# Transformer block with attention, state-space mixer and routed mixture of experts

A Trainium2 kernel in Tile, and a series of changes to it. Each change is traced through the code, then its result is given.

The kernel runs 256 tokens of width 2048 through an attention and state-space front half, a residual sum with normalisation, and a 32-expert mixture with a final normalisation. Experts are taken two at a time in 16 pairs: TensorE gathers up to 64 tokens per expert by one-hot matmuls into `xg`, runs gate, up and down products from weight tiles streamed by SyncE DMA through a ring of SBUF slots, and `combine` adds the weighted results to `acc`. VectorE and ScalarE evacuate PSUM, whose eight banks are shared out by tag: three `acc`, two `s`, two `t` and one `o`. A dynamic loop of at most seven blocks serves experts with more than 64 tokens. Tiles of one tag share slots, and each access is ordered after the conflicting accesses that the code places before it.

## The inputs

The reference program's inputs, by name, type and shape:

~~~text
x: float32 [1, 256, 2048]
positions: int32 [1, 256]
w_in: float32 [1, 2048, 4928]
cmp_k_pe: float32 [1, 32, 64]
cmp_k_w1: float32 [1, 2048, 256]
cmp_k_b1: float32 [1, 256]
cmp_k_w2: float32 [1, 256, 64]
cmp_v_pe: float32 [1, 32, 64]
cmp_v_w1: float32 [1, 2048, 256]
cmp_v_b1: float32 [1, 256]
cmp_v_w2: float32 [1, 256, 64]
conv_w: float32 [1, 4, 1, 2048]
conv_b: float32 [1, 2048]
dt_bias: float32 [1, 16]
a_log: float32 [1, 16]
d_skip: float32 [1, 16]
ssm_norm_w: float32 [1, 1024]
w_out: float32 [1, 2048, 2048]
ln1_g: float32 [1, 2048]
ln1_b: float32 [1, 2048]
w_router_group: float32 [1, 2048, 4]
b_router_group: float32 [1, 4]
w_router_expert: float32 [1, 2048, 32]
b_router_expert: float32 [1, 32]
w_gate: float32 [1, 32, 2048, 512]
w_up: float32 [1, 32, 2048, 512]
w_down: float32 [1, 32, 512, 2048]
ln2_g: float32 [1, 2048]
ln2_b: float32 [1, 2048]
~~~

## The kernel

This version passes the check below. Parts that the changes do not touch are left out, as marked.

~~~python
import math
from contextlib import ExitStack
import numpy as np
import concourse.bass as bass
import concourse.tile as tile
from concourse import mybir
from concourse._compat import with_exitstack
F32 = mybir.dt.float32
F32R = mybir.dt.float32r
BF16 = mybir.dt.bfloat16
I32 = mybir.dt.int32
AF = mybir.ActivationFunctionType
OP = mybir.AluOpType
X = mybir.AxisListType.X
PSUM = bass.MemoryType.PSUM
P = 128
T = 256
D = 2048
KT = D // P
NEG = -1.0e30
ALPHA = 2.0 ** 0.25
EPS = 1e-5
TINY = float(np.finfo(np.float32).tiny)
INV_FREQ = (np.float32(500000.0) ** (-np.arange(0, 16, 2, dtype=np.float32) / np.float32(16))).astype(np.float32)
# ... lines 25 to 27 left out
MAGIC = 12582912.0
NE = 32
CAP = 64
FE = 512
NBLK = 7
RAW = (0, 1, 2, 3)
SPLIT = ((4, 5), (6, 7), (8, 9))
XT_HI, XT_LO = (10, 11), (12, 13)
QS = (14, 15)
KS = 16
YN_HI, YN_LO = 17, 18
XBC = (19, 20)
XTOK = (19, 20)
EARLY, CMP = 16, 19
CW1 = ((14, 15), (17, 18))
KHL, QHL = 20, (17, 20)
DXS, U2, ZS = 14, 15, 16
YS_HI, YS_LO = 10, 11
ACC = (12, 13)
HP = (10, 11)
RT = 19
XGS = 19
RING = (20, 14, 16, 15, 21, 22, 23, 17, 18, 0, 1, 2, 3, 8, 9, 4, 5, 6, 7) + ACC
WORK = 23
def bcast_rows(ap, n=P):
    return bass.AP(tensor=ap.tensor, offset=ap.offset, ap=[[0, n]] + [list(d) for d in ap.ap])
@with_exitstack
def block_kernel(ctx: ExitStack, tc: tile.TileContext, I: dict, out: bass.AP):
    nc = tc.nc
    pe, dve, act, pool = nc.tensor, nc.vector, nc.scalar, nc.gpsimd
    consts = ctx.enter_context(tc.tile_pool(name="consts", bufs=1))
    big = ctx.enter_context(tc.tile_pool(name="big", bufs=1))
    ps = ctx.enter_context(tc.tile_pool(name="ps", bufs=1, space=PSUM))
    ctx.enter_context(tc.manual_schedule())
    BANKS = {"acc": 3, "s": 2, "t": 2, "o": 1}
    def bank(tag, name, dt=F32):
        return ps.tile([P, 512], dt, name=name, tag=tag, bufs=BANKS[tag])
    extra = {}
    def slot(i, name, dt=F32):
        if i > 20:
            return extra[0].tile([P, 2048], dt, name=name, tag=f"s{i}")
        return big.tile([P, 2048], dt, name=name, tag=f"s{i}")
    def f(ap):
        return ap.bitcast(F32)
    w_in, w_out = I["w_in"][0], I["w_out"][0]
    x_tok = [slot(XTOK[a], f"xtok{a}") for a in range(2)]
    def load_x(c):
        for a in range(2):
            nc.sync.dma_start(x_tok[a][:, c * 512:(c + 1) * 512], I["x"][0][a * P:(a + 1) * P, c * 512:(c + 1) * 512])
    early = slot(EARLY, "early")
    w_gd = early[:, :KT * 64].rearrange("p (k c) -> p k c", c=64)
    ident = consts.tile([P, P], F32, name="ident")
# ... lines 80 to 83 left out
    fr = fctx.enter_context(tc.tile_pool(name="front", bufs=1))
    wk = fctx.enter_context(tc.tile_pool(name="fwork", bufs=2))
# ... lines 86 to 89 left out
    pos_i = fr.tile([P, 2], I32, name="pos_i")
    nc.scalar.dma_start(pos_i, I["positions"][0].rearrange("(a p) -> p a", p=P))
    posc_i = fr.tile([16, 1], I32, name="posc_i")
# ... lines 93 to 95 left out
    dtb = fr.tile([P, 16], F32, name="dtb")
    nega = fr.tile([P, 16], F32, name="nega")
    dsk = fr.tile([P, 16], F32, name="dsk")
    cw2v = fr.tile([P, 2, 64], F32, name="cw2v")
# ... lines 100 to 103 left out
    def load_gd(c):
        r = slice(512 * c, 512 * (c + 1))
        nc.sync.dma_start(w_gd[:, 4 * c:4 * c + 4, 0:48], w_in[r, 1792:1840].rearrange("(k p) c -> p k c", p=P))
        nc.sync.dma_start(w_gd[:, 4 * c:4 * c + 4, 48:64], w_in[r, 4912:4928].rearrange("(k p) c -> p k c", p=P))
    def load_small():
        for n, r in rows:
            a = I[n]
            nc.gpsimd.dma_start(prm[off[n]:off[n] + r, :], bass.AP(tensor=a.tensor, offset=a.offset, ap=[[P, r], [1, P]]))
        nc.gpsimd.dma_start(dtb, bcast_rows(I["dt_bias"][0]))
        nc.gpsimd.dma_start(nega, bcast_rows(I["a_log"][0]))
    def load_small2():
        for j, n in enumerate(("ln1_g", "ln1_b")):
            nc.sync.dma_start(prm2[16 * j:16 * j + 16, :], I[n][0].rearrange("(k p) -> k p", p=P))
            nc.sync.dma_start(ln1[:, j], I[n][0].rearrange("(p k) -> p k", p=P))
        nc.sync.dma_start(cw2v, I["cmp_v_w2"][0].rearrange("(k p) c -> p k c", p=P))
        nc.sync.dma_start(dsk, bcast_rows(I["d_skip"][0]))
    identb = fr.tile([P, P], BF16, name="identb")
    identr = fr.tile([P, P], F32R, name="identr")
    maskb = fr.tile([P, P], BF16, name="maskb")
# ... lines 123 to 130 left out
    tri = fr.tile([P, T], F32, name="tri")
# ... lines 132 to 134 left out
    cm01 = fr.tile([P, 2, 16], F32, name="cm01")
# ... lines 136 to 138 left out
    blockm = fr.tile([P, 8], F32, name="blockm")
# ... lines 140 to 156 left out
    ones = consts.tile([P, P], F32, name="ones")
    dve.memset(ones, 1.0)
    onesb = consts.tile([P, P], BF16, name="onesb")
    dve.memset(onesb, 1.0)
    strictb = consts.tile([P, P], BF16, name="strictb")
# ... lines 162 to 164 left out
    epsc = consts.tile([P, 1], F32, name="epsc")
    dve.memset(epsc, EPS)
    slots = consts.tile([P, P], F32, name="slots")
    pool.iota(slots, pattern=[[1, P]], base=1, channel_multiplier=0, allow_small_or_imprecise_dtypes=True)
    desc = consts.tile([P, NE], F32, name="desc")
    pool.iota(desc, pattern=[[-1, NE]], base=NE, channel_multiplier=0, allow_small_or_imprecise_dtypes=True)
    bi = consts.tile([P, 8], F32, name="bi")
    pool.iota(bi, pattern=[[1, 8]], base=0, channel_multiplier=0, allow_small_or_imprecise_dtypes=True)
    ln1 = consts.tile([P, 2, KT], F32, name="ln1")
    dve.tensor_copy(identb, ident)
    dve.tensor_copy(identr, ident)
    cmneg = fr.tile([P, 2, 16], F32, name="cmneg")
    dve.tensor_scalar(cmneg, cm01, -1.0, -NEG, op0=OP.add, op1=OP.mult)
    ohr = fr.tile([64, 16], F32R, name="ohr")
# ... lines 179 to 183 left out
    NP = len(pieces)
    raws, splits = {}, {}
    def load(i):
        if i >= NP:
            return
        n, c0, w, k4 = pieces[i]
        src = w_out if n[0] == "o" else w_in
        cols = 256 if n == "a" else 512
        t = slot(RAW[i % 4], f"raw{i}").rearrange("p (k c) -> p k c", k=4)[:, :, :cols]
        nc.sync.dma_start(t, src[k4 * 512:(k4 + 1) * 512, c0:c0 + cols].rearrange("(k p) c -> p k c", p=P))
        raws[i] = t
# ... lines 195 to 218 left out
    def x_t(c):
        for a in range(2):
            pt = bank("t", "p_xt")
            for k in range(4):
                pe.transpose(pt[:, k * P:(k + 1) * P], x_tok[a][:, (4 * c + k) * P:(4 * c + k + 1) * P], ident)
            ptv = pt.rearrange("p (k t) -> p k t", k=4)
            k0 = 4 * (c % 2)
            hi = xh[c // 2][:, k0:k0 + 4, a * P:(a + 1) * P]
            act.copy(hi, ptv)
            dve.tensor_tensor(xl[c // 2][:, k0:k0 + 4, a * P:(a + 1) * P], ptv, f(hi), op=OP.subtract)
    cw1 = []
    def load_cw1(j):
        kv, h = j // 2, j % 2
        src = I["cmp_k_w1" if kv == 0 else "cmp_v_w1"][0].rearrange("(k p) c -> p k c", p=P)
        if h == 0:
            cw1.append([slot(s, "cw1").rearrange("p (k c) -> p k c", c=256) for s in CW1[kv]])
        nc.sync.dma_start(cw1[kv][h], src[:, 8 * h:8 * h + 8])
    pcol = fr.tile([P, 156], F32, name="pcol")
    cs = fr.tile([P, 2, 2, 8], F32, name="cs")
    csc = fr.tile([16, 1, 2, 8], F32, name="csc")
    def params():
        p_prm = bank("t", "p_prm")
        pe.transpose(p_prm[:, :124], prm, ident[:124, :124])
        dve.tensor_copy(pcol[:, :124], p_prm[:, :124])
    def params2():
        p_prm = bank("t", "p_prm2")
        pe.transpose(p_prm[:, :32], prm2, ident[:32, :32])
        dve.tensor_copy(pcol[:, 124:156], p_prm[:, :32])
    def rope_table(tab, pos, n, cols, name):
        pf = fr.tile([n, cols, 1], F32, name=name + "_pf")
        dve.tensor_copy(pf[:, :, 0], pos)
        ang = wk.tile([n, cols, 2, 8], F32, name=name + "_ang", tag="qrt")
        for j in range(8):
            dve.tensor_scalar(ang[:, :, :, j], pf.to_broadcast([n, cols, 2]), float(INV_FREQ[j]), None, op0=OP.mult)
        k = wk.tile([n, cols, 2, 8], F32, name=name + "_k", tag="qrs")
# ... lines 254 to 263 left out
        act.activation(tab, ang, AF.Sin)
    def rope(dst, src, cos, sin, tmp):
        x1, x2 = src[..., 0:8], src[..., 8:16]
        dve.tensor_mul(tmp[..., 0:8], x2, sin)
        dve.tensor_mul(tmp[..., 8:16], x1, sin)
        dve.tensor_mul(dst[..., 0:8], x1, cos)
        dve.tensor_mul(dst[..., 8:16], x2, cos)
        dve.tensor_sub(dst[..., 0:8], dst[..., 0:8], tmp[..., 0:8])
        dve.tensor_add(dst[..., 8:16], dst[..., 8:16], tmp[..., 8:16])
    pacc = {}
    yh, yl = {}, {}
    def xk(tl, kt):
        return tl[kt // 8][:, kt % 8]
# ... lines 277 to 321 left out
    def half_done(i, n, last):
        split(i + 2, 1)
        if last and i < NP - 1:
            evac(n, 0, pacc[n][0])
        for fn, args in mid.get(i, []):
            fn(*args)
    cmp_ = {}
    gates = fr.tile([P, 2, 16, 3], F32, name="gates")
    dt = fr.tile([P, 2, 16], F32, name="dt")
    v_sb = fr.tile([P, 2, 2, P], F32, name="v_sb")
# ... lines 332 to 335 left out
    stats = consts.tile([P, 2, 8, 6], F32, name="stats")
# ... lines 337 to 348 left out
    def evac_q(n, a, pq):
# ... lines 350 to 352 left out
        qr = wk.tile([P, 8, 64], F32, name="qr", tag="w2")
        act.activation(qr, p, AF.Copy, scale=0.125)
        tmp = wk.tile([P, 8, 16], F32, name="qrt")
        src = wk.tile([P, 8, 16], F32, name="qrs")
# ... lines 357 to 359 left out
    def split_q(n, a):
        qr, qh = qrs.pop((n, a)), qhl[n][:, a]
        act.copy(qh[:, :, 0], qr)
        dve.tensor_tensor(qh[:, :, 1], qr, f(qh[:, :, 0]), op=OP.subtract)
    def evac(n, a, pb):
# ... lines 365 to 372 left out
        elif n == "kv":
# ... lines 374 to 377 left out
            kr = wk.tile([P, 2, 2, 64], F32, name="kr", tag="w2")
            act.copy(kr, pk)
            dve.tensor_copy(v_sb[:, a], p[:, :, 1, :])
            tmp = wk.tile([P, 2, 2, 16], F32, name="krt", tag="qrt")
# ... lines 382 to 409 left out
    def final_sums(cut, a, p):
        h = cut.start // 256
        v = acc[a][:, 1536 + cut.start:1536 + cut.stop]
        dve.tensor_add(v, v, p)
        if h == 1 and a == 0:
            for b in range(2):
                sums_t(3, b, (0, 1))
        dve.bn_stats(stats[:, a, 6 + h], v)
    dta = fr.tile([P, 2, 16], F32, name="dta")
    nacs = fr.tile([P, 2, 16], F32, name="nacs")
    acr = fr.tile([64, T], F32R, name="acr")
    def gates_dt():
# ... lines 422 to 425 left out
        dneg = fr.tile([P, 2, 16], F32, name="dneg")
# ... lines 427 to 436 left out
    def decay_sums():
# ... lines 438 to 446 left out
        zero = wk.tile([64, T], F32, name="zero", tag="w1")
# ... lines 448 to 452 left out
    kcr = fr.tile([P, 2, 2, 16], F32R, name="kcr")
# ... lines 454 to 471 left out
    def cmp_hidden():
# ... lines 473 to 480 left out
        hs = wk.tile([P, 256], F32, name="hs", tag="w1")
        act.copy(hs, ph)
        cmp_[1] = hs
    def cmp_gelu():
# ... lines 485 to 489 left out
        for kv in range(2):
            b0 = off["cmp_k_b1" if kv == 0 else "cmp_v_b1"]
            ht = fr.tile([P, 2, 2, 16], F32, name=f"hidT{kv}")
# ... lines 493 to 497 left out
    def cmp_keys():
# ... lines 499 to 505 left out
        tmpc = fr.tile([16, 2, 16], F32, name="kct")
# ... lines 507 to 510 left out
    def cmp_keys_t():
        kc2 = cmp_[2]
        pkt = bank("t", "p_kct")[:, :32].rearrange("p (g c) -> p g c", g=2)
        for g in range(2):
            pe.transpose(pkt[:, g], kc2[:, g].rearrange("p u d -> p (u d)"), ident[:16, :16])
        dve.tensor_copy(kcr[:, :, 0], pkt)
        dve.tensor_tensor(kcr[:, :, 1], pkt, f(kcr[:, :, 0]), op=OP.subtract)
    vcb, pcT = {}, {}
    def cmp_values_rep(g):
        vcb["rep"] = wk.tile([P, 2, 8, 16], F32, name="rep", tag="w1")
        dve.tensor_copy(vcb["rep"], hidT[1][:, :, g, None, :].to_broadcast([P, 2, 8, 16]))
    def cmp_values(g):
        rep = vcb.pop("rep")
        vcb[g] = fr.tile([P, 8, 64], F32, name=f"vcb{g}")
        pvc = bank("t", "p_vc")[:, :64]
        for m in range(2):
            pe.matmul(pvc, rep[:, m].rearrange("p r c -> p (r c)"), cw2v[:, m], start=(m == 0), stop=(m == 1))
        dve.tensor_tensor(vcb[g], pvc[:, None, :].to_broadcast([P, 8, 64]),
                          blockm[:, :, None].to_broadcast([P, 8, 64]), op=OP.mult)
    ks_ = {}
    qs = {}
    def keys_t(a):
        if a == 0:
            ks_[0] = slot(KS, "kst", F32R).rearrange("p (h y g t) -> p h y g t", h=2, y=2, g=2)
        for h in range(2):
            pt = bank("t", "p_kt", F32R)
            for j in range(4):
                pe.transpose(pt[:, j * P:(j + 1) * P], khl[0][:, a, h, j].rearrange("p u d -> p (u d)"), identr)
            (act.copy if h else dve.tensor_copy)(
                ks_[0][:, h, :, :, a * P:(a + 1) * P], f(pt).rearrange("p (y g t) -> p y g t", y=2, g=2))
# ... lines 541 to 550 left out
    def cmp_scores(g):
        for a in range(2):
# ... lines 553 to 556 left out
            sc = wk.tile([P, 8, 16], F32, name="sc")
# ... lines 558 to 560 left out
    def cmp_softmax(g, a):
        sc = scs[g, a]
        mx = wk.tile([P, 8], F32, name="scm")
# ... lines 564 to 567 left out
        sm = wk.tile([P, 8], F32, name="scs")
# ... lines 569 to 574 left out
    def cmp_probs_t(g):
        pt = bank("t", "p_pct")
        for a in range(2):
            pe.transpose(pt[:, a * P:(a + 1) * P], scs[g, a].rearrange("p h c -> p (h c)"), ident)
        pcT[g] = fr.tile([P, T], F32, name="pcT")
        act.copy(pcT[g], pt[:, :T])
    PR, PT = {}, {}
    def scores(h):
        g, hh = h // 8, h % 8
        pr = wk.tile([P, 2, 2, T], F32, name="pr")
        nm = wk.tile([P, 2, 2], F32, name="nm")
        sm = wk.tile([P, 2, 2], F32, name="sm")
# ... lines 587 to 604 left out
    def probs_t(h):
        pr = PR.pop(h)
        PT[h] = wk.tile([P, 2, 384], F32, name="pT")
        for y in range(2):
            pt = bank("t", "p_pt")[:, :384]
            pe.transpose(pt[:, 0:P], pr[:, 0, y, 0:P], ident)
            pe.transpose(pt[:, P:2 * P], pr[:, 1, y, 0:P], ident)
            pe.transpose(pt[:, 2 * P:3 * P], pr[:, 1, y, P:2 * P], ident)
            (act.copy if y else dve.tensor_copy)(PT[h][:, y], pt)
# ... lines 614 to 631 left out
    def xbc_silu(h):
        v = xbc[h].rearrange("p c t -> p (c t)")
        act.activation(v, v, AF.Silu)
    def xs_t(j, a):
        if j == 0 and a == 0:
            ssm["dxs"] = slot(DXS, "dxs").rearrange("p (a h d) -> p a h d", a=2, d=64)
        pt = bank("t", "p_xs")
        for i in range(4):
            pe.transpose(pt[:, i * P:(i + 1) * P], xbc[0][:, 4 * j + i, a * P:(a + 1) * P], ident)
        dve.tensor_tensor(ssm["dxs"][:, a, 8 * j:8 * j + 8], pt.rearrange("p (h d) -> p h d", d=64),
                          dt[:, a, 8 * j:8 * j + 8, None].to_broadcast([P, 8, 64]), op=OP.mult)
    def decays(i):
        g = i // 2
        if i % 2 == 0:
# ... lines 646 to 648 left out
            cbm = wk.tile([P, 384], F32, name="cbm", tag="pT")
# ... lines 650 to 656 left out
        dc = wk.tile([P, 2, 384], F32, name="dc", tag="pr")
# ... lines 658 to 680 left out
    def z_silu(h):
        z = zs_[0][:, 4 * h:4 * h + 4].rearrange("p c t -> p (c t)")
        act.activation(z, z, AF.Silu)
    def gate_z(g):
        u = ssm["u2"][:, 2 * g:2 * g + 2]
        dve.tensor_mul(u, u, zs_[0][:, 2 * g:2 * g + 2])
    def norm_squares(g):
        u2 = ssm["u2"]
        if g == 0:
            yh["1"] = slot(YS_HI, "ys_hi", F32R).rearrange("p (c t) -> p c t", t=T)
            yl["1"] = slot(YS_LO, "ys_lo", F32R).rearrange("p (c t) -> p c t", t=T)
        ssm["sq", g] = wk.tile([P, 2, T], F32, name="sq", tag="w2")
        act.activation(ssm["sq", g], u2[:, 2 * g:2 * g + 2], AF.Square)
    def norm_var(g):
        sq = ssm.pop(("sq", g))
        pv = bank("t", "p_var")[:, :T]
        for n in range(2):
            pe.matmul(pv, ones, sq[:, n], start=(n == 0), stop=(n == 1))
        rs = wk.tile([P, T], F32, name="rs", tag="w1")
        act.activation(rs, pv, AF.Sqrt, scale=1.0 / 256.0, bias=epsc)
        ssm["rs", g] = rs
    def group_norm(g):
        u2 = ssm["u2"]
        rs = ssm.pop(("rs", g))
        dve.reciprocal(rs, rs)
        nw0 = off["ssm_norm_w"]
        for i in (2 * g, 2 * g + 1):
            dve.scalar_tensor_tensor(u2[:, i], u2[:, i], pcol[:, nw0 + i:nw0 + i + 1], rs, op0=OP.mult, op1=OP.mult)
    def norm_split(g):
        s = slice(2 * g, 2 * g + 2)
        act.copy(yh["1"][:, s], ssm["u2"][:, s])
        dve.tensor_tensor(yl["1"][:, s], ssm["u2"][:, s], f(yh["1"][:, s]), op=OP.subtract)
    def reload_x():
        for a in range(2):
            acc[a] = slot(ACC[a], f"acc{a}")
            nc.sync.dma_start(acc[a], I["x"][0][a * P:(a + 1) * P])
# ... lines 717 to 730 left out
    def router_weights():
        tmp = wk.tile([P, KT, 36], F32, name="rtt", tag="pr")
        dve.tensor_add(rt["sel"], ident[:, 0:36], ident[:, 64:100])
        pool.tensor_tensor(tmp, rt["w"], pcol[:, 140:156, None].to_broadcast([P, KT, 36]), op=OP.mult)
        dve.tensor_reduce(rt["bw"][:, 1], tmp.rearrange("p k c -> p c k"), axis=X, op=OP.add)
        pool.tensor_tensor(rt["w"], rt["w"], pcol[:, 124:140, None].to_broadcast([P, KT, 36]), op=OP.mult)
        dve.tensor_reduce(rt["bw"][:, 0], rt["w"].rearrange("p k c -> p c k"), axis=X, op=OP.add)
    def router_sums():
        pw = bank("t", "p_rw")[:, :72]
        pe.matmul(pw, ones, rt["bw"].rearrange("p v c -> p (v c)"), start=True, stop=True)
        dve.tensor_scalar(rt["cw"][:, 0], pw[:, :36], -1.0, None, op0=OP.mult)
        dve.tensor_tensor(rt["cw"][:, 1], pw[:, 36:], rt["b"], op=OP.add)
    def sums_t(c, a, ks=(0, 1, 2, 3)):
        pt = bank("t", "p_at")
        for k in ks:
            pe.transpose(pt[:, k * P:(k + 1) * P], acc[a][:, c * 512 + k * P:c * 512 + (k + 1) * P], ident)
        s = slice(ks[0], ks[-1] + 1)
        act.copy(rt["at"][a][:, s], pt.rearrange("p (k t) -> p k t", k=4)[:, s])
    def router(c, a, ks):
        for k in ks:
            pe.matmul(rt["lg"][:, a], rt["at"][a][:, k], rt["w"][:, 4 * c + k], start=False, stop=(k == 3),
                      skip_group_check=True)
    def router_t(c):
        if c == 0:
            rt["lt"] = bank("s", "p_lt")[:, :T]
        for k2, a, u in [(k2, a, u) for k2 in (0, 2) for a in range(2) for u in range(2)]:
            k = k2 + u
            pe.matmul(rt["lt"][64 * u:64 * u + 36, a * P:(a + 1) * P], rt["w"][:, 4 * c + k], rt["at"][a][:, k],
                      start=(c == 0 and k < 2 and a == 0), stop=(c == 2 and k > 1), skip_group_check=True)
    def router_back():
        lt = rt["lts"]
        dve.memset(lt, 0.0)
        for u in range(2):
            r = slice(64 * u, 64 * u + 36)
            (act.copy if u else dve.tensor_copy)(lt[r], rt["lt"][r])
    def router_sum():
        rt["lg"] = bank("s", "p_lg")[:, :72].rearrange("p (a c) -> p a c", a=2)
        for a in range(2):
            pe.matmul(rt["lg"][:, a], rt["lts"][:, a * P:(a + 1) * P], rt["sel"], start=(a == 0), stop=False,
                      skip_group_check=True)
    fill, mid = {}, {}
    def at_mid(i, fn, *args):
        mid.setdefault(i, []).append((fn, args))
    def at_piece(i, fn, *args):
        fill.setdefault(i, []).append((fn, args))
    at_mid(0, x_t, 2)
    at_mid(1, x_t, 3)
# ... lines 778 to 845 left out
    at_mid(55, router_sum)
    wgate, wup, wdown = I["w_gate"][0], I["w_up"][0], I["w_down"][0]
    LASTP = NE // 2 - 1
    DOWN = [(c, 512 * c, 512) for c in range(4)]
    DOWN_LAST = [(c // 2, 256 * c, 256) for c in range(8)]
    GU = [(k, 4) for k in range(0, KT, 4)], [(k, 2) for k in range(0, KT, 2)]
    items = []
    for pr in range(NE // 2):
        gu = [(nm, src, 2 * pr + u, q) for nm, src in (("g", wgate), ("u", wup)) for q in GU[pr == LASTP] for u in range(2)]
        dn = [("d", wdown, 2 * pr + u, (lo, w)) for c, lo, w in (DOWN_LAST if pr == LASTP else DOWN) for u in range(2)]
        items += gu[:14] + dn[:5] + gu[14:] + dn[5:] if pr == 0 else gu + dn
        if pr == LASTP - 2:
            items.append(("row", None, -1, None))
    ring = {"next": 0, "tiles": {}, "free": list(RING)}
    def second(i):
        return items[i][2] == 2 * LASTP + 1
    def ring_load(n=1):
        for i in range(ring["next"], min(ring["next"] + n, len(items))):
            nm, src, e, q = items[i]
            if second(i):
                at, t = ring["open"]
            else:
                at = ring["free"].pop(0)
                t = slot(at, "w" + nm)
                ring["open"] = at, t
            ring["next"] = i + 1
            ring["tiles"][nm, e, q] = t, at
            if nm == "row":
                for j, n in enumerate(("ln2_g", "ln2_b")):
                    nc.sync.dma_start(t[4 * j:4 * j + 4, :512], I[n][0].rearrange("(c d) -> c d", c=4))
                continue
            if e // 2 == LASTP:
                t = t[:, 1024 * (e % 2):1024 * (e % 2) + 1024]
            if nm == "d":
                lo, w = q
                t = t.rearrange("p (f d) -> p f d", f=4)
                nc.sync.dma_start(t, src[e].rearrange("(p f) d -> p f d", p=P)[:, :, lo:lo + w])
            else:
                nc.sync.dma_start(t, src[e].rearrange("(p k) f -> p (k f)", p=P)[:, q[0] * FE:(q[0] + q[1]) * FE])
                t = t.rearrange("p (k f) -> p k f", f=FE)
            ring["tiles"][nm, e, q] = t, at
    def ring_take(*key):
        t, at = ring["tiles"].pop(key)
        shared = any(o == at for _, o in ring["tiles"].values())
        if at not in ACC and at != WORK and not shared:
            ring["free"].append(at)
        return t
    def ring_fill():
        while ring["next"] < len(items) and (ring["free"] or second(ring["next"])):
            ring_load()
    x_t(0)
# ... lines 897 to 900 left out
    for i in range(NP):
        split(i + 2, 0)
        mm(i)
        for fn, args in fill.get(i, []):
            fn(*args)
        if i == 44:
            ring_load(3)
        if i == 48:
            fctx.close()
            extra[0] = ctx.enter_context(tc.tile_pool(name="extra", bufs=1))
            mo = ctx.enter_context(tc.tile_pool(name="moe", bufs=1))
            mw = ctx.enter_context(tc.tile_pool(name="mwork", bufs=1))
            gb1 = mo.tile([8, 512], F32, name="gb1", tag="gb1")
            for j, n in enumerate(("ln1_g", "ln1_b")):
                nc.sync.dma_start(gb1[4 * j:4 * j + 4], I[n][0].rearrange("(c d) -> c d", c=4))
            descf = mo.tile([P, NE], F32, name="descf")
            dve.tensor_scalar(descf, desc, 1.0 / 64.0, None, op0=OP.mult)
            ring_load(6)
    ring_load(len(RING) - 11)
    hpm = {a: slot(HP[a], f"hp{a}").rearrange("p (k q) -> p k q", q=P) for a in range(2)}
    def norm_stats(st, name):
        mv = mo.tile([P, 2, 2], F32, name="mv" + name)
        for a in range(2):
            dve.bn_aggr(mv[:, a], st[:, a])
        rstd = mo.tile([P, 2], F32, name="rstd" + name)
        act.activation(rstd, mv[:, :, 1], AF.Sqrt, bias=epsc)
        dve.reciprocal(rstd, rstd)
        nmr = mo.tile([P, 2], F32, name="nmr" + name)
        return mv[:, :, 0], rstd, nmr
    lg = mo.tile([P, 2, 36], F32, name="lg")
    sums_t(3, 0, (2, 3))
# ... lines 932 to 935 left out
    alid = mo.tile([8, 8], F32, name="alid")
    dve.tensor_scalar(alid, ident[:8, :8], ALPHA, None, op0=OP.mult)
    for a in range(2):
        router(3, a, (2, 3))
    hv = [hpm[a].rearrange("p k q -> p q k") for a in range(2)]
    av = [acc[a].rearrange("p (q k) -> p q k", k=KT) for a in range(2)]
    for a in range(2):
        dve.scalar_tensor_tensor(lg[:, a], rt["cw"][:, 0], mean[:, a:a + 1], rt["lg"][:, a], op0=OP.mult, op1=OP.add)
    for a in range(2):
        dve.scalar_tensor_tensor(lg[:, a], lg[:, a], rstd[:, a:a + 1], rt["cw"][:, 1], op0=OP.mult, op1=OP.add)
    dve.scalar_tensor_tensor(nmr, mean, -1.0, rstd, op0=OP.mult, op1=OP.mult)
    for c in range(4):
        for a in range(2):
            act.activation(hv[a][:, :, 4 * c:4 * c + 4], av[a][:, :, 4 * c:4 * c + 4], AF.Identity,
                           scale=rstd[:, a:a + 1], bias=nmr[:, a:a + 1])
    RES = {}
    def res_rows(j, tag="acc"):
        RES[j] = bank(tag, "p_row")
        pe.matmul(RES[j], alid[:, j:j + 1].to_broadcast([8, P]), gb1, start=True, stop=True)
    FIRST = (0, 1)
    for j in FIRST:
        res_rows(j)
    def residual(j, a):
        c = j % 4
        v = acc[a][:, 512 * c:512 * c + 512]
        if j < 4:
            t = v if c in FIRST else bank("acc", "p_rt")
            dve.tensor_tensor(t.rearrange("p (q k) -> p q k", k=KT), hv[a][:, 32 * c:32 * c + 32],
                              RES[j].rearrange("p (q k) -> p q k", k=KT), op=OP.mult)
            if c not in FIRST:
                dve.tensor_add(v, v, t)
        else:
            dve.tensor_tensor(v, v, RES[j], op=OP.add)
    def small_t(name, shape, dt_=F32):
        return mo.tile([P] + list(shape), dt_, name=name)
# ... lines 971 to 979 left out
    for a in range(2):
        dve.scalar_tensor_tensor(el[:, a].rearrange("p (g e) -> p g e", g=4), key4[:, a, :, None].to_broadcast([P, 4, 8]),
                                 NEG, lg[:, a, 4:36].rearrange("p (g e) -> p g e", g=4), op0=OP.mult, op1=OP.add)
    top = small_t("top", [2, 8])
    key = small_t("key", [2, NE])
# ... lines 985 to 990 left out
    for a in range(2):
        dve.scalar_tensor_tensor(key[:, a], el[:, a], top[:, a, 1:2], key[:, a], op0=OP.is_gt, op1=OP.add)
    for a in range(2):
        dve.max(topk[:, a], key[:, a])
# ... lines 995 to 1002 left out
    R = small_t("R", [2, NE])
    dve.scalar_tensor_tensor(R, prk[:, 0:2], 1.0, Mb, op0=OP.add, op1=OP.mult)
    SEL, SW = {}, {}
    def one_hots(pr):
        S = mw.tile([P, 2, P], F32, name="S", bufs=2)
        dve.tensor_tensor(S.rearrange("p a (u s) -> p a u s", u=2), slots[:, None, None, :CAP].to_broadcast([P, 2, 2, CAP]),
                          R[:, :, 2 * pr:2 * pr + 2, None].to_broadcast([P, 2, 2, CAP]), op=OP.is_equal)
        SEL[pr] = S
    def gather(dst, S, c):
        pg = bank("t", "p_g")
        for k in range(4):
            for a in range(2):
                pe.matmul(pg[:, k * P:(k + 1) * P], hpm[a][:, 4 * c + k], S[:, a], start=(a == 0), stop=(a == 1))
        for k in range(4):
            kk = 4 * c + k
            if c % 2:
                act.activation(dst[:, kk], pg[:, k * P:(k + 1) * P], AF.Identity, scale=ln1[:, 0, kk:kk + 1],
                               bias=ln1[:, 1, kk:kk + 1])
            else:
                dve.tensor_scalar(dst[:, kk], pg[:, k * P:(k + 1) * P], ln1[:, 0, kk:kk + 1],
                                  ln1[:, 1, kk:kk + 1], op0=OP.mult, op1=OP.add)
    def weights_t(pr):
        S = SEL.pop(pr)
        pt = bank("o", "p_sw")
        for a in range(2):
            pe.transpose(pt[:, a * P:(a + 1) * P], S[:, a], ident)
        for a in range(2):
            pe.matmul(pt[:, T:T + 2], S[:, a], wt[:, a, 2 * pr:2 * pr + 2], start=(a == 0), stop=(a == 1),
                      skip_group_check=True)
        swT = mw.tile([P, T], F32R, name="swT")
        wsl = mw.tile([P, 1], F32, name="wsl")
        act.copy(swT, pt[:, :T])
        for u in range(2):
            act.copy(wsl[64 * u:64 * u + 64], pt[64 * u:64 * u + 64, T + u:T + u + 1])
        SW[pr] = swT, wsl
    def weighted(py, wsl, i):
        w = py.shape[-1]
        hi, lo = [WK[0][:, 512 * j:512 * j + w] for j in (i % 2, 2 + i % 2)]
        act.activation(hi, py, AF.Copy, scale=wsl)
        dve.scalar_tensor_tensor(lo, py, wsl, f(hi), op0=OP.mult, op1=OP.subtract)
        return hi, lo
    def combine(swT, ys, lo, w, fin=None, init=False):
        s = slice(lo, lo + w)
        for a in range(2):
            pc = bank("acc", "p_co")[:, :w]
            for y, part in enumerate(ys):
                pe.matmul(pc, swT[:, a * P:(a + 1) * P], part, start=(y == 0), stop=(y == 1))
            if init:
                dve.tensor_copy(acc[a][:, s], pc)
            else:
                dve.tensor_add(acc[a][:, s], acc[a][:, s], pc)
            if fin:
                for h in range(lo, lo + w, 256):
                    dve.bn_stats(st2[:, a, h // 256], acc[a][:, h:h + 256])
    def sums_first(lo, w):
        pcs = [bank("acc", "p_co")[:, :w] for _ in range(2)]
        for a in range(2):
            pe.matmul(pcs[a], ident, acc[a][:, lo:lo + w], start=True, stop=False)
        return pcs
    def combine_last(pcs, swT, ys, lo, w):
        for y, part in enumerate(ys):
            for a in range(2):
                pe.matmul(pcs[a], swT[:, a * P:(a + 1) * P], part, start=False, stop=(y == 1))
        for a in range(2):
            dve.bn_stats(st2[:, a, lo // 256], pcs[a])
            act.copy(acc[a][:, lo:lo + w], pcs[a])
    def hidden(pg, pu, xg):
        am, aT = xg[:, 8:12].rearrange("p k s -> p (k s)"), xg[:, 12:16]
        act.activation(am, pg, AF.Silu)
        dve.tensor_mul(am, am, pu)
        yield
        pt = bank("o", "p_ht")
        for q in range(4):
            pe.transpose(pt[:, q * P:(q + 1) * P], am[:, q::4], ident)
        act.copy(aT, pt.rearrange("p (q s) -> p q s", q=4))
        yield aT
    WK = {}
    wt = small_t("wt", [2, NE])
    cnt = small_t("cnt", [NE])
    def weights():
        eg = small_t("eg", [2, 4])
        dve.tensor_tensor(eg, lg[:, :, 0:4], mg[:, :, None].to_broadcast([P, 2, 4]), op=OP.subtract)
        act.activation(eg, eg, AF.Exp)
        r2 = small_t("r2", [2])
# ... lines 1087 to 1090 left out
        wa = small_t("wa", [2])
        dve.tensor_scalar(wa, r2, 1.0, None, op0=OP.add)
        dve.tensor_mul(wa, wa, gg)
        dve.reciprocal(wa, wa)
# ... lines 1095 to 1097 left out
        for a in range(2):
            dve.tensor_scalar(wt[:, a], el[:, a], top[:, a, 0:1], wa[:, a:a + 1], op0=OP.is_equal, op1=OP.mult)
            dve.scalar_tensor_tensor(wt[:, a], wt[:, a], wb[:, a:a + 1], Mb[:, a], op0=OP.add, op1=OP.mult)
    tabi = small_t("tabi", [9], I32)
    ind = small_t("ind", [8, NE])
    base = small_t("base", [8])
    def block_table():
# ... lines 1105 to 1110 left out
        end = small_t("end", [NE])
        dve.tensor_tensor_scan(end, nb, nb2, 0.0, op0=OP.add, op1=OP.add)
        beg = small_t("beg", [NE])
        dve.tensor_sub(beg, end, nb)
# ... lines 1115 to 1121 left out
        dve.reduce_max(tab[:, 0:8], tmp, axis=X)
        dve.tensor_scalar(tab[:, 0:8], tab[:, 0:8], -1.0, float(NE), op0=OP.mult, op1=OP.add)
        dve.tensor_scalar(tab[:, 0:8], tab[:, 0:8], float(NE - 1), None, op0=OP.min)
        dve.tensor_copy(tab[:, 8:9], end[:, NE - 1:NE])
# ... lines 1126 to 1128 left out
        dve.tensor_sub(base, bi, base)
        dve.tensor_scalar(base, base, float(P), float(CAP), op0=OP.mult, op1=OP.add)
    gb = {}
    def split_rows2():
        raw = ring_take("row", -1, None)[:8, :512]
        gb["rows"] = mo.tile([64, 512], F32R, name="gb2", tag="gb1")
        gb["one"] = mo.tile([64, 8], F32R, name="one2")
        dve.memset(f(gb["rows"]), 0.0)
        dve.tensor_add(gb["one"], ident[:64, 0:8], ident[:64, 32:40])
        act.copy(gb["rows"][:8], raw)
        dve.tensor_tensor(gb["rows"][32:40], raw, f(gb["rows"][:8]), op=OP.subtract)
    def rows2(j):
        if j % 4 == 0:
            gb[j // 4] = slot(ring["free"].pop(0), f"row{j // 4}")
        p = bank("acc", "p_row")
        pe.matmul(p, gb["one"][:40, j:j + 1].to_broadcast([40, P]), gb["rows"][:40], start=True, stop=True)
        act.copy(gb[j // 4][:, 512 * (j % 4):512 * (j % 4) + 512], p)
    st2 = mo.tile([P, 2, 8, 6], F32, name="st2")
    one_hots(0)
    dve.tensor_copy(cnt, prk[:, 2])
    xg = slot(XGS, "xg").rearrange("p (k s) -> p k s", s=P)
    gather(xg, SEL[0], 0)
    ring_fill()
    besides = {(0, "g", 0): [(gather, xg, SEL[0], 1), (gather, xg, SEL[0], 2)], (0, "g", 1): [(gather, xg, SEL[0], 3)],
               (0, "u", 0): [(weights,)],
               (1, "u", 0): [(block_table,)], (LASTP, "u", 0): [(weights_t, LASTP)],
               (LASTP - 1, "g", 0): [(split_rows2,)]}
    for j in range(2, 8):
        besides[j, "g", 0] = [(res_rows, j)]
        besides[j, "g", 1] = [(residual, j, 0)]
        besides[j, "g", 2] = [(residual, j, 1)]
    for j in range(8):
        besides.setdefault((LASTP, "g" if j < 2 else "u", (3, 3, 0, 0, 0, 1, 1, 1)[j]), []).append((rows2, j))
    for pr in range(NE // 2):
        pg, pu = bank("s", "p_gate"), bank("s", "p_up")
        for nm, pp in (("g", pg), ("u", pu)):
            for q in GU[pr == LASTP]:
                tl = [ring_take(nm, 2 * pr + u, q) for u in range(2)]
                for k in range(q[1]):
                    kk = q[0] + k
                    for u in range(2):
                        pe.matmul(pp[64 * u:64 * u + 64, :], xg[:, kk, 64 * u:64 * u + 64], tl[u][:, k],
                                  start=(kk == 0), stop=(kk == KT - 1), skip_group_check=True)
                ring_fill()
                for fn, *args in besides.get((pr, nm, (q[0] + q[1]) / 4 - 1), []):
                    fn(*args)
        if pr < LASTP:
            one_hots(pr + 1)
        if pr == 0:
            WK[0] = slot(WORK, "work", F32R)
        xg = slot(XGS, "xg").rearrange("p (k s) -> p k s", s=P)
        hid = hidden(pg, pu, xg)
        next(hid)
        if pr < LASTP:
            gather(xg, SEL[pr + 1], 0)
            gather(xg, SEL[pr + 1], 1)
        if pr == 0:
            for a in range(2):
                acc[a] = slot(ACC[a], f"sum{a}")
            for j in FIRST:
                for a in range(2):
                    residual(j, a)
        aT = next(hid)
        if pr < LASTP:
            weights_t(pr)
        late = None
        for i, (c, lo, w) in enumerate(DOWN_LAST if pr == LASTP else DOWN):
            tl = [ring_take("d", 2 * pr + u, (lo, w)) for u in range(2)]
            py = bank("t" if pr == LASTP else "acc", "p_dn")[:, :w]
            for q in range(4):
                for u in range(2):
                    pe.matmul(py[64 * u:64 * u + 64, :], aT[:, q, 64 * u:64 * u + 64], tl[u][:, q], start=(q == 0),
                              stop=(q == 3), skip_group_check=True)
            ring_fill()
            ys = weighted(py, SW[pr][1], i)
            if late:
                combine(*late)
            if pr < LASTP and c in (0, 3):
                gather(xg, SEL[pr + 1], 2 + (c == 3))
            late = (SW[pr][0], ys, lo, w, pr == LASTP, pr == 0 and c not in FIRST)
        if pr < LASTP:
            combine(*late)
        else:
            combine_last(sums_first(*late[2:4]), *late[:4])
        SW.pop(pr)
    OVER = ring["free"][:4]
    nblk = nc.values_load(tabi[0:1, 8:9], min_val=0, max_val=NBLK)
    ov = mw
    with tc.For_i(0, nblk, 1) as b:
        e = nc.values_load(tabi[0:1, bass.ds(b, 1)], engines=[mybir.EngineType.SP], min_val=0, max_val=NE - 1)
        indb = ov.tile([P, NE], F32, name="indb")
        dve.tensor_copy(indb, ind[:, bass.ds(b, 1), :].rearrange("p o e -> p (o e)"))
        baseb = ov.tile([P, 1], F32, name="baseb")
        dve.tensor_copy(baseb, base[:, bass.ds(b, 1)])
        S = ov.tile([P, 2, P], F32, name="oS", tag="S", bufs=2)
        rs = ov.tile([P, 2, 2], F32, name="ors")
        for a in range(2):
            t1 = ov.tile([P, NE], F32, name="ot1")
# ... lines 1227 to 1231 left out
            dve.tensor_scalar(S[:, a], slots, rs[:, a, 0:1], None, op0=OP.is_equal)
        xg = slot(XGS, "oxg").rearrange("p (k s) -> p k s", s=P)
        for c in range(4):
            gather(xg, S, c)
        pt = bank("o", "p_sw")
        for a in range(2):
            pe.transpose(pt[:, a * P:(a + 1) * P], S[:, a], ident)
        for a in range(2):
            pe.matmul(pt[:, T:T + 1], S[:, a], rs[:, a, 1:2], start=(a == 0), stop=(a == 1), skip_group_check=True)
        swT = ov.tile([P, T], F32R, name="oswT", tag="swT")
        wsl = ov.tile([P, 1], F32, name="owsl", tag="wsl")
        act.copy(swT, pt[:, :T])
        act.copy(wsl, pt[:, T:T + 1])
        pg, pu = bank("s", "p_gate"), bank("s", "p_up")
        n = 0
        for src, pp in ((wgate, pg), (wup, pu)):
            for q in range(4):
                t = slot(OVER[n % 4], "w_o")
                n += 1
                nc.sync.dma_start(t, src[bass.ds(e, 1)].rearrange("o (p q k) f -> p (o q) (k f)", p=P, q=4)[:, q])
                t = t.rearrange("p (k f) -> p k f", f=FE)
                for k in range(4):
                    kk = 4 * q + k
                    pe.matmul(pp, xg[:, kk], t[:, k], start=(kk == 0), stop=(kk == KT - 1))
        hid = hidden(pg, pu, slot(XGS, "oam").rearrange("p (k s) -> p k s", s=P))
        next(hid)
        aT = next(hid)
        for c in range(4):
            t = slot(OVER[n % 4], "w_o").rearrange("p (f d) -> p f d", f=4)
            n += 1
            nc.sync.dma_start(t, wdown[bass.ds(e, 1)].rearrange("o (p f) d -> p (o f) d", p=P)[:, :, c * 512:(c + 1) * 512])
            py = bank("acc", "p_dn")
            for q in range(4):
                pe.matmul(py, aT[:, q], t[:, q], start=(q == 0), stop=(q == 3))
            ys = weighted(py, wsl, c)
            combine(swT, ys, 512 * c, 512, True)
    mean, rstd, nmr = norm_stats(st2, "2")
    dve.scalar_tensor_tensor(nmr, mean, -1.0, rstd, op0=OP.mult, op1=OP.mult)
    units = [(a, slice(c * 512, (c + 1) * 512)) for a in range(2) for c in range(4)]
    def normed(i):
        a, s = units[i]
        act.activation(acc[a][:, s], acc[a][:, s], AF.Identity, scale=rstd[:, a:a + 1], bias=nmr[:, a:a + 1])
    def scaled(i):
        a, s = units[i]
        v = acc[a][:, s]
        if i % 2 == 0:
            dve.scalar_tensor_tensor(v, v, mean[:, a:a + 1], gb[0][:, s], op0=OP.subtract, op1=OP.mult)
        else:
            dve.tensor_mul(v, v, gb[0][:, s])
    def shifted(i):
        a, s = units[i]
        v = acc[a][:, s]
        if i % 2 == 0:
            dve.scalar_tensor_tensor(v, v, rstd[:, a:a + 1], gb[1][:, s], op0=OP.mult, op1=OP.add)
        else:
            pool.tensor_tensor(v, v, gb[1][:, s], op=OP.add)
    def store(i):
        a, s = units[i]
        nc.sync.dma_start(out[0][a * P:(a + 1) * P, s], acc[a][:, s])
    for i in (1, 3, 5, 7):
        normed(i)
    for fn, i in ((scaled, 0), (shifted, 0), (scaled, 1), (shifted, 1), (scaled, 3), (shifted, 3), (scaled, 2), (scaled, 5),
                  (shifted, 5), (shifted, 2), (scaled, 7), (shifted, 7), (scaled, 4), (shifted, 4), (scaled, 6),
                  (shifted, 6)):
        fn(i)
    for i in (0, 1, 3, 2, 5, 4, 7, 6):
        store(i)
_INS = ['x', 'positions', 'w_in', 'cmp_k_pe', 'cmp_k_w1', 'cmp_k_b1', 'cmp_k_w2', 'cmp_v_pe', 'cmp_v_w1',
        'cmp_v_b1', 'cmp_v_w2', 'conv_w', 'conv_b', 'dt_bias', 'a_log', 'd_skip', 'ssm_norm_w', 'w_out', 'ln1_g',
        'ln1_b', 'w_router_group', 'b_router_group', 'w_router_expert', 'b_router_expert', 'w_gate', 'w_up',
        'w_down', 'ln2_g', 'ln2_b']
def kernel(**inputs):
    import concourse.bacc as bacc
# ... lines 1305 to 1307 left out
    for name in _INS:
        a = np.ascontiguousarray(inputs[name])
        arrays["in_" + name] = a
        aps[name] = nc.dram_tensor("in_" + name, a.shape, mybir.dt.from_np(a.dtype), kind="ExternalInput").ap()
    out = nc.dram_tensor("out", (1, T, D), F32, kind="ExternalOutput").ap()
    with tile.TileContext(nc) as tc:
        block_kernel(tc, aps, out)
    r = run_bass_kernel_spmd(nc, [arrays], core_ids=[0])
    return r.results[0]["out"]
~~~

## The check

Each version is built for the chip and then run in the instruction-level simulator with its race detector on. The run must end, and the outputs must be finite and agree with the reference within bounds. A version can fail by a data race (a PSUM bank conflict among them), a semaphore race, a deadlock, NaN or inf, wrong values, a read of memory that it has not written, or a refusal by the build. The simulator fills memory that was never written with NaN and refuses most reads of bytes that still belong to an earlier tile. Tile gives a tile its slot at its first write; tiles of one tag take their slots in the order in which the code first writes them, while other ready work may be reordered; a deadlock over slots is found when the kernel is built.

## Change 1, to the kernel above

~~~diff
--- before.py
+++ after.py
@@ -848,17 +848,14 @@
     LASTP = NE // 2 - 1
     DOWN = [(c, 512 * c, 512) for c in range(4)]
     DOWN_LAST = [(c // 2, 256 * c, 256) for c in range(8)]
-    GU = [(k, 4) for k in range(0, KT, 4)], [(k, 2) for k in range(0, KT, 2)]
     items = []
     for pr in range(NE // 2):
-        gu = [(nm, src, 2 * pr + u, q) for nm, src in (("g", wgate), ("u", wup)) for q in GU[pr == LASTP] for u in range(2)]
+        gu = [(nm, src, 2 * pr + u, q) for nm, src in (("g", wgate), ("u", wup)) for q in range(4) for u in range(2)]
         dn = [("d", wdown, 2 * pr + u, (lo, w)) for c, lo, w in (DOWN_LAST if pr == LASTP else DOWN) for u in range(2)]
         items += gu[:14] + dn[:5] + gu[14:] + dn[5:] if pr == 0 else gu + dn
-        if pr == LASTP - 2:
-            items.append(("row", None, -1, None))
     ring = {"next": 0, "tiles": {}, "free": list(RING)}
     def second(i):
-        return items[i][2] == 2 * LASTP + 1
+        return items[i][0] == "d" and items[i][3][1] == 256 and items[i][2] % 2 == 1
     def ring_load(n=1):
         for i in range(ring["next"], min(ring["next"] + n, len(items))):
             nm, src, e, q = items[i]
@@ -868,22 +865,16 @@
                 at = ring["free"].pop(0)
                 t = slot(at, "w" + nm)
                 ring["open"] = at, t
-            ring["next"] = i + 1
-            ring["tiles"][nm, e, q] = t, at
-            if nm == "row":
-                for j, n in enumerate(("ln2_g", "ln2_b")):
-                    nc.sync.dma_start(t[4 * j:4 * j + 4, :512], I[n][0].rearrange("(c d) -> c d", c=4))
-                continue
-            if e // 2 == LASTP:
-                t = t[:, 1024 * (e % 2):1024 * (e % 2) + 1024]
             if nm == "d":
                 lo, w = q
-                t = t.rearrange("p (f d) -> p f d", f=4)
+                h = 4 * w * (second(i))
+                t = t[:, h:h + 4 * w].rearrange("p (f d) -> p f d", f=4)
                 nc.sync.dma_start(t, src[e].rearrange("(p f) d -> p f d", p=P)[:, :, lo:lo + w])
             else:
-                nc.sync.dma_start(t, src[e].rearrange("(p k) f -> p (k f)", p=P)[:, q[0] * FE:(q[0] + q[1]) * FE])
+                nc.sync.dma_start(t, src[e].rearrange("(p q k) f -> p q (k f)", p=P, q=4)[:, q])
                 t = t.rearrange("p (k f) -> p k f", f=FE)
             ring["tiles"][nm, e, q] = t, at
+            ring["next"] = i + 1
     def ring_take(*key):
         t, at = ring["tiles"].pop(key)
         shared = any(o == at for _, o in ring["tiles"].values())
@@ -910,7 +901,7 @@
             extra[0] = ctx.enter_context(tc.tile_pool(name="extra", bufs=1))
             mo = ctx.enter_context(tc.tile_pool(name="moe", bufs=1))
             mw = ctx.enter_context(tc.tile_pool(name="mwork", bufs=1))
-            gb1 = mo.tile([8, 512], F32, name="gb1", tag="gb1")
+            gb1 = mo.tile([8, 512], F32, name="gb1")
             for j, n in enumerate(("ln1_g", "ln1_b")):
                 nc.sync.dma_start(gb1[4 * j:4 * j + 4], I[n][0].rearrange("(c d) -> c d", c=4))
             descf = mo.tile([P, NE], F32, name="descf")
@@ -959,7 +950,7 @@
         c = j % 4
         v = acc[a][:, 512 * c:512 * c + 512]
         if j < 4:
-            t = v if c in FIRST else bank("acc", "p_rt")
+            t = v if c in FIRST else RES[j]
             dve.tensor_tensor(t.rearrange("p (q k) -> p q k", k=KT), hv[a][:, 32 * c:32 * c + 32],
                               RES[j].rearrange("p (q k) -> p q k", k=KT), op=OP.mult)
             if c not in FIRST:
@@ -1129,19 +1120,15 @@
         dve.tensor_sub(base, bi, base)
         dve.tensor_scalar(base, base, float(P), float(CAP), op0=OP.mult, op1=OP.add)
     gb = {}
-    def split_rows2():
-        raw = ring_take("row", -1, None)[:8, :512]
-        gb["rows"] = mo.tile([64, 512], F32R, name="gb2", tag="gb1")
-        gb["one"] = mo.tile([64, 8], F32R, name="one2")
-        dve.memset(f(gb["rows"]), 0.0)
-        dve.tensor_add(gb["one"], ident[:64, 0:8], ident[:64, 32:40])
-        act.copy(gb["rows"][:8], raw)
-        dve.tensor_tensor(gb["rows"][32:40], raw, f(gb["rows"][:8]), op=OP.subtract)
+    def load_rows2():
+        gb["rows"] = mo.tile([8, 512], F32, name="gb1")
+        for j, n in enumerate(("ln2_g", "ln2_b")):
+            nc.sync.dma_start(gb["rows"][4 * j:4 * j + 4], I[n][0].rearrange("(c d) -> c d", c=4))
     def rows2(j):
         if j % 4 == 0:
             gb[j // 4] = slot(ring["free"].pop(0), f"row{j // 4}")
         p = bank("acc", "p_row")
-        pe.matmul(p, gb["one"][:40, j:j + 1].to_broadcast([40, P]), gb["rows"][:40], start=True, stop=True)
+        pe.matmul(p, ident[:8, j:j + 1].to_broadcast([8, P]), gb["rows"], start=True, stop=True)
         act.copy(gb[j // 4][:, 512 * (j % 4):512 * (j % 4) + 512], p)
     st2 = mo.tile([P, 2, 8, 6], F32, name="st2")
     one_hots(0)
@@ -1152,7 +1139,7 @@
     besides = {(0, "g", 0): [(gather, xg, SEL[0], 1), (gather, xg, SEL[0], 2)], (0, "g", 1): [(gather, xg, SEL[0], 3)],
                (0, "u", 0): [(weights,)],
                (1, "u", 0): [(block_table,)], (LASTP, "u", 0): [(weights_t, LASTP)],
-               (LASTP - 1, "g", 0): [(split_rows2,)]}
+               (LASTP - 1, "g", 0): [(load_rows2,)]}
     for j in range(2, 8):
         besides[j, "g", 0] = [(res_rows, j)]
         besides[j, "g", 1] = [(residual, j, 0)]
@@ -1162,15 +1149,15 @@
     for pr in range(NE // 2):
         pg, pu = bank("s", "p_gate"), bank("s", "p_up")
         for nm, pp in (("g", pg), ("u", pu)):
-            for q in GU[pr == LASTP]:
+            for q in range(4):
                 tl = [ring_take(nm, 2 * pr + u, q) for u in range(2)]
-                for k in range(q[1]):
-                    kk = q[0] + k
+                for k in range(4):
+                    kk = 4 * q + k
                     for u in range(2):
                         pe.matmul(pp[64 * u:64 * u + 64, :], xg[:, kk, 64 * u:64 * u + 64], tl[u][:, k],
                                   start=(kk == 0), stop=(kk == KT - 1), skip_group_check=True)
                 ring_fill()
-                for fn, *args in besides.get((pr, nm, (q[0] + q[1]) / 4 - 1), []):
+                for fn, *args in besides.get((pr, nm, q), []):
                     fn(*args)
         if pr < LASTP:
             one_hots(pr + 1)
~~~

The change gives every gate and up load a full ring slot, loads the `ln2` rows by `load_rows2` into a tile named `gb1`, and multiplies into `RES[j]` in `residual` for chunks outside `FIRST`. Two things are to be checked: whether the earlier `gb1` tile has had its last read before `load_rows2` writes its slot, and whether `RES[j]` holds the broadcast row at each `residual` call reading it.

`res_rows(j)` is the printed reader of the first `gb1` tile. It runs for 0 and 1 before the pair loop, and for 2 to 7 through `besides[j, "g", 0] = [(res_rows, j)]`, so its last read falls in pair 7. `load_rows2` stands at `(LASTP - 1, "g", 0)`, which is pair 14. A slot passes on only after every access of its former tile, and all of these lie at least seven pairs earlier in the code. The slot is safe.

In pair j, `res_rows(j)` fills `RES[j]` at q = 0, `residual(j, 0)` runs at q = 1 and `residual(j, 1)` at q = 2. For j = 2 and 3 the chunk is outside `FIRST`, so `t = v if c in FIRST else RES[j]` makes the product's destination its own input.

`residual(2, 0)` therefore leaves `hv[0]` times the row in `RES[2]`. No line refills the bank, and `residual(2, 1)` multiplies `hv[1]` by that product and adds it to `acc[1]`. Tokens 128 to 255 get a wrong residual in columns 1024 to 2047.

Verdict: it gives wrong values.

Result: the version gave wrong values.

~~~text
output 0 (1, 256, 2048): relative error 6.992e-01 (under 2e-2 is asked for); farthest at (0, 212, 1547): -94.42484283447266 for 26.883874893188477
~~~

## Change 2, to the kernel above

~~~diff
--- before.py
+++ after.py
@@ -848,17 +848,14 @@
     LASTP = NE // 2 - 1
     DOWN = [(c, 512 * c, 512) for c in range(4)]
     DOWN_LAST = [(c // 2, 256 * c, 256) for c in range(8)]
-    GU = [(k, 4) for k in range(0, KT, 4)], [(k, 2) for k in range(0, KT, 2)]
     items = []
     for pr in range(NE // 2):
-        gu = [(nm, src, 2 * pr + u, q) for nm, src in (("g", wgate), ("u", wup)) for q in GU[pr == LASTP] for u in range(2)]
+        gu = [(nm, src, 2 * pr + u, q) for nm, src in (("g", wgate), ("u", wup)) for q in range(4) for u in range(2)]
         dn = [("d", wdown, 2 * pr + u, (lo, w)) for c, lo, w in (DOWN_LAST if pr == LASTP else DOWN) for u in range(2)]
         items += gu[:14] + dn[:5] + gu[14:] + dn[5:] if pr == 0 else gu + dn
-        if pr == LASTP - 2:
-            items.append(("row", None, -1, None))
     ring = {"next": 0, "tiles": {}, "free": list(RING)}
     def second(i):
-        return items[i][2] == 2 * LASTP + 1
+        return items[i][0] == "d" and items[i][3][1] == 256 and items[i][2] % 2 == 1
     def ring_load(n=1):
         for i in range(ring["next"], min(ring["next"] + n, len(items))):
             nm, src, e, q = items[i]
@@ -868,22 +865,16 @@
                 at = ring["free"].pop(0)
                 t = slot(at, "w" + nm)
                 ring["open"] = at, t
-            ring["next"] = i + 1
-            ring["tiles"][nm, e, q] = t, at
-            if nm == "row":
-                for j, n in enumerate(("ln2_g", "ln2_b")):
-                    nc.sync.dma_start(t[4 * j:4 * j + 4, :512], I[n][0].rearrange("(c d) -> c d", c=4))
-                continue
-            if e // 2 == LASTP:
-                t = t[:, 1024 * (e % 2):1024 * (e % 2) + 1024]
             if nm == "d":
                 lo, w = q
-                t = t.rearrange("p (f d) -> p f d", f=4)
+                h = 4 * w * (second(i))
+                t = t[:, h:h + 4 * w].rearrange("p (f d) -> p f d", f=4)
                 nc.sync.dma_start(t, src[e].rearrange("(p f) d -> p f d", p=P)[:, :, lo:lo + w])
             else:
-                nc.sync.dma_start(t, src[e].rearrange("(p k) f -> p (k f)", p=P)[:, q[0] * FE:(q[0] + q[1]) * FE])
+                nc.sync.dma_start(t, src[e].rearrange("(p q k) f -> p q (k f)", p=P, q=4)[:, q])
                 t = t.rearrange("p (k f) -> p k f", f=FE)
             ring["tiles"][nm, e, q] = t, at
+            ring["next"] = i + 1
     def ring_take(*key):
         t, at = ring["tiles"].pop(key)
         shared = any(o == at for _, o in ring["tiles"].values())
@@ -910,7 +901,7 @@
             extra[0] = ctx.enter_context(tc.tile_pool(name="extra", bufs=1))
             mo = ctx.enter_context(tc.tile_pool(name="moe", bufs=1))
             mw = ctx.enter_context(tc.tile_pool(name="mwork", bufs=1))
-            gb1 = mo.tile([8, 512], F32, name="gb1", tag="gb1")
+            gb1 = mo.tile([8, 512], F32, name="gb1")
             for j, n in enumerate(("ln1_g", "ln1_b")):
                 nc.sync.dma_start(gb1[4 * j:4 * j + 4], I[n][0].rearrange("(c d) -> c d", c=4))
             descf = mo.tile([P, NE], F32, name="descf")
@@ -959,7 +950,7 @@
         c = j % 4
         v = acc[a][:, 512 * c:512 * c + 512]
         if j < 4:
-            t = v if c in FIRST else bank("acc", "p_rt")
+            t = v if c in FIRST else WK[0][:, 512:1024]
             dve.tensor_tensor(t.rearrange("p (q k) -> p q k", k=KT), hv[a][:, 32 * c:32 * c + 32],
                               RES[j].rearrange("p (q k) -> p q k", k=KT), op=OP.mult)
             if c not in FIRST:
@@ -1129,19 +1120,15 @@
         dve.tensor_sub(base, bi, base)
         dve.tensor_scalar(base, base, float(P), float(CAP), op0=OP.mult, op1=OP.add)
     gb = {}
-    def split_rows2():
-        raw = ring_take("row", -1, None)[:8, :512]
-        gb["rows"] = mo.tile([64, 512], F32R, name="gb2", tag="gb1")
-        gb["one"] = mo.tile([64, 8], F32R, name="one2")
-        dve.memset(f(gb["rows"]), 0.0)
-        dve.tensor_add(gb["one"], ident[:64, 0:8], ident[:64, 32:40])
-        act.copy(gb["rows"][:8], raw)
-        dve.tensor_tensor(gb["rows"][32:40], raw, f(gb["rows"][:8]), op=OP.subtract)
+    def load_rows2():
+        gb["rows"] = mo.tile([8, 512], F32, name="gb1")
+        for j, n in enumerate(("ln2_g", "ln2_b")):
+            nc.sync.dma_start(gb["rows"][4 * j:4 * j + 4], I[n][0].rearrange("(c d) -> c d", c=4))
     def rows2(j):
         if j % 4 == 0:
             gb[j // 4] = slot(ring["free"].pop(0), f"row{j // 4}")
         p = bank("acc", "p_row")
-        pe.matmul(p, gb["one"][:40, j:j + 1].to_broadcast([40, P]), gb["rows"][:40], start=True, stop=True)
+        pe.matmul(p, ident[:8, j:j + 1].to_broadcast([8, P]), gb["rows"], start=True, stop=True)
         act.copy(gb[j // 4][:, 512 * (j % 4):512 * (j % 4) + 512], p)
     st2 = mo.tile([P, 2, 8, 6], F32, name="st2")
     one_hots(0)
@@ -1152,7 +1139,7 @@
     besides = {(0, "g", 0): [(gather, xg, SEL[0], 1), (gather, xg, SEL[0], 2)], (0, "g", 1): [(gather, xg, SEL[0], 3)],
                (0, "u", 0): [(weights,)],
                (1, "u", 0): [(block_table,)], (LASTP, "u", 0): [(weights_t, LASTP)],
-               (LASTP - 1, "g", 0): [(split_rows2,)]}
+               (LASTP - 1, "g", 0): [(load_rows2,)]}
     for j in range(2, 8):
         besides[j, "g", 0] = [(res_rows, j)]
         besides[j, "g", 1] = [(residual, j, 0)]
@@ -1162,15 +1149,15 @@
     for pr in range(NE // 2):
         pg, pu = bank("s", "p_gate"), bank("s", "p_up")
         for nm, pp in (("g", pg), ("u", pu)):
-            for q in GU[pr == LASTP]:
+            for q in range(4):
                 tl = [ring_take(nm, 2 * pr + u, q) for u in range(2)]
-                for k in range(q[1]):
-                    kk = q[0] + k
+                for k in range(4):
+                    kk = 4 * q + k
                     for u in range(2):
                         pe.matmul(pp[64 * u:64 * u + 64, :], xg[:, kk, 64 * u:64 * u + 64], tl[u][:, k],
                                   start=(kk == 0), stop=(kk == KT - 1), skip_group_check=True)
                 ring_fill()
-                for fn, *args in besides.get((pr, nm, (q[0] + q[1]) / 4 - 1), []):
+                for fn, *args in besides.get((pr, nm, q), []):
                     fn(*args)
         if pr < LASTP:
             one_hots(pr + 1)
~~~

The change gives every gate and up load a full ring slot, loads the `ln2` rows by `load_rows2`, and puts the product in `residual` into `WK[0][:, 512:1024]` for chunks outside `FIRST`. Two things are to be checked: whether those columns hold nothing `combine` still needs when `residual` writes them, and whether `gb1` has had its last `res_rows` read before `load_rows2` reuses its slot.

`weighted` puts `hi` and `lo` at column blocks `i % 2` and `2 + i % 2`, so columns 512 to 1023 hold `hi` for i = 1 and 3. The last reader in a pair is the closing `combine(*late)`, which takes the i = 3 parts. `residual` uses these columns only for j = 2 and 3, at q = 1 and 2 of the gate matmuls in pairs 2 and 3, after the preceding pair's closing `combine`. The next writer is `weighted` with i = 1, in the down loop behind those gates. Each product is consumed by the `dve.tensor_add(v, v, t)` that follows it, and `RES[j]` is only read, so the call for a = 1 still finds the row. `WK[0]` has existed since pair 0. Overlapping accesses keep this order, so nothing needed is lost.

`gb1` is read by `res_rows` for j = 0 to 7, and j = 7 belongs to pair 7. `load_rows2` is issued in pair 14, and its DMA into the single-buffered slot waits for all accesses of the old tile. None is issued later, so the wait is met.

Verdict: it passes the check.

Result: the version passed the check.

## Change 3, on top of change 2

~~~diff
--- before.py
+++ after.py
@@ -950,7 +950,7 @@
         c = j % 4
         v = acc[a][:, 512 * c:512 * c + 512]
         if j < 4:
-            t = v if c in FIRST else WK[0][:, 512:1024]
+            t = v if c in FIRST else bank("acc", "p_rt")
             dve.tensor_tensor(t.rearrange("p (q k) -> p q k", k=KT), hv[a][:, 32 * c:32 * c + 32],
                               RES[j].rearrange("p (q k) -> p q k", k=KT), op=OP.mult)
             if c not in FIRST:
@@ -1251,12 +1251,13 @@
             for q in range(4):
                 pe.matmul(py, aT[:, q], t[:, q], start=(q == 0), stop=(q == 3))
             ys = weighted(py, wsl, c)
-            combine(swT, ys, 512 * c, 512, True)
+            combine(swT, ys, 512 * c, 512, st2)
     mean, rstd, nmr = norm_stats(st2, "2")
     dve.scalar_tensor_tensor(nmr, mean, -1.0, rstd, op0=OP.mult, op1=OP.mult)
     units = [(a, slice(c * 512, (c + 1) * 512)) for a in range(2) for c in range(4)]
-    def normed(i):
-        a, s = units[i]
+    for i, (a, s) in enumerate(units):
+        if i % 2 == 0:
+            continue
         act.activation(acc[a][:, s], acc[a][:, s], AF.Identity, scale=rstd[:, a:a + 1], bias=nmr[:, a:a + 1])
     def scaled(i):
         a, s = units[i]
@@ -1272,17 +1273,11 @@
             dve.scalar_tensor_tensor(v, v, rstd[:, a:a + 1], gb[1][:, s], op0=OP.mult, op1=OP.add)
         else:
             pool.tensor_tensor(v, v, gb[1][:, s], op=OP.add)
-    def store(i):
-        a, s = units[i]
-        nc.sync.dma_start(out[0][a * P:(a + 1) * P, s], acc[a][:, s])
-    for i in (1, 3, 5, 7):
-        normed(i)
-    for fn, i in ((scaled, 0), (shifted, 0), (scaled, 1), (shifted, 1), (scaled, 3), (shifted, 3), (scaled, 2), (scaled, 5),
-                  (shifted, 5), (shifted, 2), (scaled, 7), (shifted, 7), (scaled, 4), (shifted, 4), (scaled, 6),
+        nc.sync.dma_start(out[0][a * P:(a + 1) * P, s], v)
+    for fn, i in ((scaled, 0), (scaled, 1), (shifted, 1), (shifted, 0), (scaled, 3), (shifted, 3), (scaled, 2), (scaled, 5),
+                  (shifted, 2), (shifted, 5), (scaled, 4), (scaled, 7), (shifted, 4), (shifted, 7), (scaled, 6),
                   (shifted, 6)):
         fn(i)
-    for i in (0, 1, 3, 2, 5, 4, 7, 6):
-        store(i)
 _INS = ['x', 'positions', 'w_in', 'cmp_k_pe', 'cmp_k_w1', 'cmp_k_b1', 'cmp_k_w2', 'cmp_v_pe', 'cmp_v_w1',
         'cmp_v_b1', 'cmp_v_w2', 'conv_w', 'conv_b', 'dt_bias', 'a_log', 'd_skip', 'ssm_norm_w', 'w_out', 'ln1_g',
         'ln1_b', 'w_router_group', 'b_router_group', 'w_router_expert', 'b_router_expert', 'w_gate', 'w_up',
~~~

The change moves the temporary in `residual` to an `acc` bank, passes `st2` as `fin` in the overflow loop, and issues each output store inside `shifted` in a new unit order. Two things are to be checked: whether `if fin:` accepts `st2` and takes the branch as `True` did, and whether every unit's `normed` or `scaled` step precedes its `shifted` step and store.

`combine` uses its parameter only in `if fin:`, and the lines under it name `st2` from the enclosing scope. The value passed is a tile object of shape `[P, 2, 8, 6]`. A Python object is true by default, and a length taken from its leading axis would be 128. The branch therefore runs `bn_stats` for both halves of each 512-column chunk, refreshing 16 entries over four chunks and two values of `a`.

The `enumerate` loop issues the Identity step for units 1, 3, 5 and 7 before any `scaled` call. The list then has `scaled` in the order 0, 1, 3, 2, 5, 4, 7, 6 and `shifted` in the order 1, 0, 3, 2, 5, 4, 7, 6. Each unit appears once in each, with `scaled` first. The DMA follows both branches of `shifted` and reads `v`, so it waits for that unit's last write. Eight stores cover the output.

In `residual`, `RES[j]` and two `p_rt` tiles fill three `acc` banks. Each VectorE line has one PSUM input, which the Trainium skill's PSUM page allows.

Verdict: it passes the check.

Result: the version passed the check.

## Change 4, on top of change 2

~~~diff
--- before.py
+++ after.py
@@ -950,7 +950,7 @@
         c = j % 4
         v = acc[a][:, 512 * c:512 * c + 512]
         if j < 4:
-            t = v if c in FIRST else WK[0][:, 512:1024]
+            t = v if c in FIRST else bank("acc", "p_rt")
             dve.tensor_tensor(t.rearrange("p (q k) -> p q k", k=KT), hv[a][:, 32 * c:32 * c + 32],
                               RES[j].rearrange("p (q k) -> p q k", k=KT), op=OP.mult)
             if c not in FIRST:
@@ -1187,11 +1187,14 @@
                     pe.matmul(py[64 * u:64 * u + 64, :], aT[:, q, 64 * u:64 * u + 64], tl[u][:, q], start=(q == 0),
                               stop=(q == 3), skip_group_check=True)
             ring_fill()
-            ys = weighted(py, SW[pr][1], i)
+            if pr == LASTP:
+                ys = weighted(py, SW[pr][1], i)
             if late:
                 combine(*late)
-            if pr < LASTP and c in (0, 3):
-                gather(xg, SEL[pr + 1], 2 + (c == 3))
+            if pr < LASTP:
+                ys = weighted(py, SW[pr][1], i)
+            if pr < LASTP and c < 2:
+                gather(xg, SEL[pr + 1], c + 2)
             late = (SW[pr][0], ys, lo, w, pr == LASTP, pr == 0 and c not in FIRST)
         if pr < LASTP:
             combine(*late)
~~~

The change moves the `residual` temporary to an `acc` bank, calls `weighted` after the preceding `combine` in all pairs but the last, and issues the last two gathers at `c` 0 and 1. Two things are to be checked: whether three `acc` banks suffice while `py` waits across `combine`, and whether `xg[:, 12:16]` holds `aT` until its last down matmul.

In pairs 0 to 14, `py` takes one `acc` bank, and the `combine(*late)` behind it takes two more, one per `a`. Each `pc` is read by its own VectorE add or copy inside `combine`, and `weighted` then reads `py`. One plus two is the three that `BANKS` grants, and the next `py` is first written after that read in the code. The banks suffice.

`hidden` yields `aT` as `xg[:, 12:16]`, and the down matmuls of all four chunks read it. `gather` writes `dst[:, kk]` with `kk = 4 * c + k`. Under `c < 2`, the call `gather(xg, SEL[pr + 1], c + 2)` writes blocks 8 to 11 after chunk 0, where `am` has already been transposed. After chunk 1 it writes blocks 12 to 15, which are `aT`.

The matmuls of chunks 0 and 1 read the hidden values, ScalarE then writes the next pair's tokens over them, and the matmuls of chunks 2 and 3 read those tokens. The accesses are ordered, so this is no race. Columns 1024 to 2047 of `acc` receive wrong down products in 15 pairs.

Verdict: it gives wrong values.

Result: the version gave wrong values.

~~~text
output 0 (1, 256, 2048): relative error 1.446e-01 (under 2e-2 is asked for); farthest at (0, 155, 1516): 11.838186264038086 for -0.9765781164169312
~~~
